# A change to a kernel

A Trainium2 kernel in raw Bass. Each change is traced through the code before it is run; then its result is given, and at the end why.

## The inputs

From the reference program:

~~~python
D_MODEL = 1024
BATCH = 1
SEQ = 256
DEPTH = 2
CHUNK = 64
BRANCH_W = 512
N_BRANCH = 3
EPS = 1e-6
SG_BLOCK = 128
SG_GROUPS = 4
SG_GROUP_W = BRANCH_W // SG_GROUPS
MLA_HEADS = 8
MLA_NOPE = 64
MLA_ROPE = 32
MLA_QK = MLA_NOPE + MLA_ROPE
MLA_V = 64
MLA_Q_RANK = 256
MLA_KV_RANK = 128
ROPE_THETA = 10000.0
Q_BLOCK = 128
GLA_HEADS = 4
GLA_DK = 64
GLA_DV = 128
GLA_GATE_RANK = 16
GLA_TAU = 16.0
SPLITS = (BRANCH_W, BRANCH_W, BRANCH_W,
          MLA_Q_RANK, MLA_KV_RANK, MLA_ROPE, MLA_HEADS * MLA_V,
          GLA_HEADS * GLA_DK, GLA_HEADS * GLA_DK, GLA_HEADS * GLA_DV,
          GLA_GATE_RANK, GLA_HEADS * GLA_DV,
          N_BRANCH * D_MODEL)
IN_COLS = sum(SPLITS)
DEPTH_2 = 1
HEAD_DIM = 64
GRID_W = 64
N_MEM = 256
NA_HEADS = 6
NA_WIN_ROWS = 8
NA_WIN_COLS = 16
ML_HEADS = 4
ML_CHUNK = 64
GDN_HEADS = 6
GDN_CHUNK = 64
CONV_K = 5
N_DIR = 2
XA_HEADS = 4
XA_HEAD_DIM = D_MODEL // XA_HEADS
D_FF = 4 * D_MODEL
NA_WIDTH = NA_HEADS * HEAD_DIM
def setup_inputs(seed=0):
    out = dict(first_inputs(seed))
    for name, value in second_inputs(seed + 1).items():
        if name != "x":
            out[name + "_2"] = value
    return out
def setup_inputs(seed=0):
    import zlib
    import numpy as np
    out = dict(_drawn_inputs(seed))
    spreads = {}
    factors = {'sg_ln_g': 8.0,
     'sg_ln_b': 8.0,
     'sg_b': 7.864,
     'mla_cq_g': 8.0,
     'mla_ckv_g': 8.0,
     'mla_q_g': 8.0,
     'mla_k_g': 8.0,
     'gla_o_g': 5.069,
     'norm_mix_w_2': 3.162,
     'na_rel_bias_2': 8.0,
     'ml_i_bias_2': 64.0,
     'ml_norm_w_2': 28.445,
     'gdn_norm_w_2': 8.0,
     'norm_xa_w_2': 8.0,
     'norm_mem_w_2': 8.0,
     'norm_ffn_w_2': 11.812,
     'norm_out_w_2': 8.13}
    for name, (base, spread) in spreads.items():
        noise = np.random.default_rng([zlib.crc32(name.encode()), seed]).standard_normal(out[name].shape)
        drawn = base * np.exp(spread * noise) if base else spread * noise
        out[name] = jnp.asarray(drawn.astype(out[name].dtype))
    for name, factor in factors.items():
        out[name] = (out[name] * factor).astype(out[name].dtype)
    return out
~~~

## The kernel

This version passes the check below. Parts that the changes do not touch are left out, as marked.

~~~python
from contextlib import ExitStack
import numpy as np
import concourse.bass as bass
from concourse import mybir
from concourse.alu_op_type import AluOpType as ALU
F32 = mybir.dt.float32
F32R = mybir.dt.float32r
I32 = mybir.dt.int32
I8 = mybir.dt.int8
ACT = mybir.ActivationFunctionType
X = mybir.AxisListType.X
P = 128
S = 256
T = S // P
D = 1024
KD = D // P
BANK = 512
EPS = 1e-6
NEG = -1e30
RSQRT_GUESS = 0x5F3759DF
DEPTH = 2
# ... lines 22 to 33 left out
NGATE = 6
# ... lines 35 to 42 left out
NH, HD, GW = 6, 64, 64
MLH = 4
# ... lines 45 to 55 left out
CHUNKS = 4
CHUNK_W = KD // CHUNKS * 528
RAW, RING_HI = 6, 4
LAYER_CHUNKS = CHUNKS * (len(SLOTS1) + NGATE + 3 + 2)
# ... lines 60 to 62 left out
def bc(ap, pos, n):
    dims = [list(d) for d in ap.ap]
    dims.insert(pos, [0, n])
    return bass.AP(tensor=ap.tensor, offset=ap.offset, ap=dims)
def build(nc, A, out):
    ctx = ExitStack()
    with ctx:
# ... lines 70 to 73 left out
        def ev(name):
            if name not in sems:
                sems[name] = ctx.enter_context(nc.semaphore(name))
            return sems[name]
# ... lines 78 to 85 left out
        xT = sb("xT", [P, KD, S])
        xn = sb("xn", [P, T * D])
        hT = sb("hT", [P, 2, KD, S], F32R)
# ... lines 89 to 117 left out
        psum = ctx.enter_context(nc.psum_tensor("psum", [P, 8, BANK], F32))
# ... lines 119 to 121 left out
            if len(shape) == 1:
                return ap
            names = "abcde"[:len(shape)]
            return ap.rearrange("p (%s) -> p %s" % (" ".join(names), " ".join(names)),
                                **dict(zip(names[1:], shape[1:])))
        proj = at(proj_all, 0, T, COL_GATE)
        gate = at(arena, 0, 3 * KD, S)
        RA, RB, RC, PB = 6144, 9216, 13312, 17408
        qk = at(arena, RA, T, 2 * MH, MQK)
        sc = at(arena, RA, 3, 1024)
        qkT = at(arena, RB, 2 * MH, S)
        pT = at(arena, RB, 3, MH, P)
        tmp = at(arena, RC, 3072)
        y0T = at(tmp, 1024, 4, S)
        mv = at(arena, RC + 3072, T, MH * NOPE)
        yT = at(arena_r, RB, 2, 2, 4, S)
        sgw = at(arena, PB, 4, P)
        sgwT = at(arena, PB + 512, 4, P)
        ln_g = at(arena, PB + 1024, 512)
        ln_b = at(arena, PB + 1536, 512)
        wuq = at(arena, PB + 2048, 2, MH * MQK)
        wukv = at(arena, PB + 3584, 1024)
        qk_g = at(arena, PB + 4608, 2, MQK)
        o_g = at(arena, PB + 4800, GDV)
        wgu = at(arena, PB + 4928, 256)
        rows = at(arena, PB + 5952, P)
        gate_rows = at(arena, 512, P)
        N_LAYER_DMA = 10
        N_ROWS_DMA = 10
        N_SECOND_DMA = 30
        merged = at(arena, RA, KD, S)
        x_sq = at(arena, RC, KD, S)
        sq_sum = at(arena, RC + 2048, S)
        gate_b = sb("gate_b", [P, 3 * KD * DEPTH])
        rx = sb("rx", [P, T])
        rx_more = sb("rx_more", [P, T])
        rx_row = sb("rx_row", [P, S])
        flag = sb("flag", [P, 1])
        ang, ang1, ang2 = at(arena, 0, T, HALF), at(arena, 0, T * HALF), at(arena, 64, T * HALF)
        cn = at(xn, 0, T, 384)
        cT = at(xn, 768, 3, S)
        glrT = at(xn, 0, S)
        gl_la = at(xn, 1024, T, 256)
        gl_b = at(xn, 1536, T, 256)
        gl_qk = at(arena, RA, T, 512)
        gl_ks = at(arena, RA + 1024, T, 256)
        gl_e = at(arena, RA + 1536, T, 256)
        gl_st = at(arena, RA + 2048, 3, 2, P)
        gl_e2 = at(xn, 512, T, 256)
        gl_qkT = at(arena, RB, 4, S)
        gl_att = at(arena, RB + 1024, T, 4, P)
        gl_o = at(arena, RC, T, 512)
        gl_sq = at(arena, RC + 1024, T, 512)
        proj2 = at(proj_all, 0, T, 2600)
        gd = at(proj_all, 5200, T, 1152)
        gd_th = at(arena, 6144, 9, S)
        nstrict = at(proj_all, 7504, 2, CH)
        first = at(proj_all, 7760, 2, 64)
        mirror = at(proj_all, 7888, P)
# ... lines 181 to 202 left out
        na_raw = at(arena, 17280, T, NH, S)
# ... lines 204 to 217 left out
        y2T = at(arena_r, 12288, 2, KD, S)
        xaT = at(arena_r, 0, 2, KD, S)
# ... lines 220 to 244 left out
        x_oT = at(arena_r, 14336, 2, KD, S)
        out_g = at(arena, 18432, D)
        xq_T = at(arena, 19456, KD, S)
# ... lines 248 to 287 left out
        lo_at = {}
        def w_cols(w, c0, n, more=False):
            rows_ = KD // CHUNKS
            for c in range(CHUNKS):
                src = w[c * rows_ * P:(c + 1) * rows_ * P, c0:c0 + n].rearrange("(k p) n -> p k n", p=P)
                if more:
                    i = len(chunks) - CHUNKS + c
                    parts, k, width = chunks[i]
                    chunks[i] = (parts + [(width, n, src)], k, width + n)
                else:
                    chunks.append(([(0, n, src)], rows_, n))
# ... lines 299 to 308 left out
        for l in range(DEPTH):
# ... lines 310 to 334 left out
            w_cols(A["w_ff1_2"][0], BANK * i, BANK)
        for i in range(8):
            w_rows(A["w_ff2_2"][0], 4 * P * i)
        block = ctx.enter_context(nc.Block())
        @block.tensor
        def _(pe):
            mm = nc.tensor.matmul
            turn_ = nc.tensor.transpose
            used = [0]
            x_parts = [0, 0]
            def take_chunk():
                c = used[0]
                used[0] += 1
                if x_parts[1]:
                    x_parts[0] += 2
                    x_parts[1] -= 1
                    pe.wait_ge(ev("xlo_ready"), x_parts[0])
                pe.wait_ge(ev("wlo_ready"), c + 1)
                return chunk_view(ring_hi, RING_HI, c), chunk_view(ring_lo, RAW, c)
            def chunk_used(m):
                m.then_inc(ev("chunk_used"), 1)
                made["chunk_used"] = made.get("chunk_used", 0) + 1
                release.append((ev("chunk_used"), made["chunk_used"]))
            def slot_done(name):
                release.append((bank_full[where[name][0]], where[name][1]))
            def split_mm(b, lhs, rhs, start, stop, **how):
                mm(b, lhs[0], rhs[0], start=start, stop=False, **how)
                mm(b, lhs[0], rhs[1], start=False, stop=False, **how)
                return mm(b, lhs[1], rhs[0], start=False, stop=stop, **how)
            def parts_of(x_, *where_):
                return [x_[(slice(None), z, *where_)] for z in range(2)]
            def squares_sum(i):
                def stage():
                    pe.wait_ge(ev("sq_sum_ready"), i + 1)
                    b = open_bank(pe, ("ms", i))
                    for t in range(T):
                        m = mm(b[:, t:t + 1], sq_sum[:, t * P:(t + 1) * P], ones[:, 0:1], start=True, stop=True)
                    filled(m, ("ms", i))
                return stage
            def rms_row(i):
                def stage():
                    pe.wait_ge(ev("rx_ready"), i + 1)
                    b = open_bank(pe, ("rx_row", i))
                    for t in range(T):
                        m = mm(b[:, t * P:(t + 1) * P], rx[:, t:t + 1].to_broadcast([P, P]), ident[:, :], start=True, stop=True)
                    filled(m, ("rx_row", i))
                return stage
            def hold(names):
                banks = [open_bank(pe, n) for n in names]
                held.update(where[n][0] for n in names)
                return banks
            def let_go(names):
                held.difference_update(where[n][0] for n in names)
            def run(steps, after={}):
                for c, _ in enumerate(steps):
                    if c in after:
                        after[c]()
            def cols_steps(tag, lhs, parts=1):
                names = [(*tag, t, q) for t in range(T) for q in range(parts)]
                banks = dict(zip(names, hold(names)))
                for c in range(CHUNKS):
                    w = take_chunk()
                    n = w[0].shape[2] // parts
                    for t in range(T):
                        for q in range(parts):
                            b = banks[(*tag, t, q)]
                            for j in range(KD // CHUNKS):
                                k = KD // CHUNKS * c + j
                                m = split_mm(b[:, 0:n], parts_of(lhs, k, slice(t * P, (t + 1) * P)),
                                            [z[:, j, q * n:(q + 1) * n] for z in w],
                                            start=(k == 0), stop=(k == KD - 1))
# ... lines 406 to 413 left out
            def gemm_cols(tag, lhs, parts=1, after={}):
                run(cols_steps(tag, lhs, parts), after)
            def gemm_rows(tag, lhs, parts, ready):
                banks = [open_bank(pe, (*tag, t, h)) for t in range(T) for h in range(2)]
                def product(k, w, t, h):
                    return split_mm(banks[2 * t + h], parts_of(lhs, k, slice(t * P, (t + 1) * P)),
                                    [z[:, 0, h * BANK:(h + 1) * BANK] for z in w], start=(k == 0), stop=(k == 4 * parts - 1))
                for part in range(parts - 1):
                    ready(part)
                    for k in range(4):
                        w = take_chunk()
                        for t in range(T):
                            for h in range(2):
                                m = product(4 * part + k, w, t, h)
                        chunk_used(m)
                ready(parts - 1)
                k0 = 4 * (parts - 1)
                last_ones = []
                for t in range(T):
                    for h in range(2):
                        for k in range(4):
                            if len(last_ones) == k:
                                last_ones.append(take_chunk())
                            m = product(k0 + k, last_ones[k], t, h)
                        filled(m, (*tag, t, h))
                for _ in range(4):
                    slot_done((*tag, 1, 1))
            def rows_T_steps(tag, rhs, n, ready, pair=2):
                names = [(*tag, g) for g in range(4)]
                banks = hold(names)
                def product(k, w, f):
                    m = split_mm(banks[f // 2][:, (f % 2) * S:(f % 2 + 1) * S], [z[:, 0, f * P:(f + 1) * P] for z in w],
                                 parts_of(rhs, k, slice(None)), start=(k == 0 and f % 2 == 0), stop=(k == n - 1),
                                 skip_group_check=True)
                    if k == n - 1 and f % 2:
                        filled(m, (*tag, f // 2))
                    return m
                for k in range(n - pair):
                    ready(k)
                    w = take_chunk()
                    for f in range(KD):
                        m = product(k, w, f)
                    chunk_used(m)
                    yield k
                ready(n - 1)
                last_ones = [take_chunk() for _ in range(pair)]
                for f in range(KD):
                    for i in range(pair):
                        product(n - pair + i, last_ones[i], f)
                for _ in range(pair):
                    slot_done((*tag, 3))
                let_go(names)
                yield n - pair
            def gemm_rows_T(tag, rhs, n, ready, pair=2):
                run(rows_T_steps(tag, rhs, n, ready, pair))
            def T_steps(tag, rhs, tiles=4):
                names = [(*tag, g) for g in range((tiles + 1) // 2)]
                banks = hold(names)
                for c in range(CHUNKS):
                    w = take_chunk()
                    for f in range(tiles):
                        b = banks[f // 2][:, (f % 2) * S:(f % 2 + 1) * S]
                        for j in range(KD // CHUNKS):
                            k = KD // CHUNKS * c + j
                            m = split_mm(b, [z[:, j, f * P:(f + 1) * P] for z in w], parts_of(rhs, k, slice(None)),
                                        start=(k == 0 and f % 2 == 0), stop=(k == KD - 1), skip_group_check=True)
                        if c == CHUNKS - 1 and (f % 2 or f == tiles - 1):
                            filled(m, (*tag, f // 2))
                    if c < CHUNKS - 1:
                        chunk_used(m)
                    else:
                        slot_done(names[-1])
                        let_go(names)
                    yield c
            def gemm_T(tag, rhs, tiles=4, after={}):
                run(T_steps(tag, rhs, tiles), after)
            pe.wait_ge(ev("ident_ready"), 1)
            pe.wait_ge(ev("norm_in"), 16)
            b = open_bank(pe, "norm_cols")
            filled(turn_(b[:, 0:R_MIX], rows[0:R_MIX, :], ident[0:R_MIX, 0:R_MIX]), "norm_cols")
            pe.wait_ge(ev("x_in"), 16 * T)
            for g in range(4):
                b = open_bank(pe, ("x0", g))
                for k in range(2):
                    for t in range(T):
                        c = t * D + (2 * g + k) * P
                        m = turn_(b[:, k * S + t * P:k * S + (t + 1) * P], xn[:, c:c + P], ident[:, :])
                filled(m, ("x0", g))
            for l in range(DEPTH):
                def p1(i, after={}):
                    gemm_cols(("p1", l, i), hT, parts=SLOTS1[i][2], after=after)
                def gates(i):
                    gemm_T(("gate", l, i), hT)
                x_parts[:] = [KD * l, CHUNKS]
# ... lines 508 to 576 left out
                for t in range(T):
                    b = pv[t]
                    for pr in range(MH // 2):
                        for k in range(t + 1):
                            for z in range(2):
                                h = 2 * pr + z
                                src = pT[:, 0, h, :] if t == 0 else pT[:, 1 + h // 4, 2 * (h % 4) + k, :]
                                m = mm(b[64 * z:64 * z + 64, pr * P:(pr + 1) * P], mv[:, k, h * NOPE:(h + 1) * NOPE], src,
# ... lines 585 to 649 left out
                for t in range(T):
                    b = open_bank(pe, ("go", l, t), 2)
                    for h in range(GH):
                        c = BANK * (h % 2) + (h // 2) * P
                        mm(b[:, c:c + P], gl_att[:, t, 2 * (h % 2) + h // 2, :], proj[:, t, COL_VC + h * P:COL_VC + (h + 1) * P],
                           start=(h < 2), stop=True, skip_group_check=True)
                    for pr in range(GH // 2):
                        for n in range(max(1, 2 * t), 2 * t + 2):
                            r = CH * (n % 2)
                            for z in range(2):
                                o, c = 64 * z, BANK * z + pr * P
                                m = mm(b[r:r + CH, c:c + P], gl_qkT[o:o + 64, pr, n * CH:(n + 1) * CH],
                                       gl_st[o:o + 64, n - 1, pr, :], start=False, stop=True, skip_group_check=True)
# ... lines 663 to 683 left out
                gemm_rows_T(("wo", l), hT, KD, lambda k: pe.wait_ge(ev("mlo_ready"), 4 * l + k // 2 + 1))
# ... lines 685 to 689 left out
            def chunk_pairs(tag, heads, n, lhs, rhs):
                banks = [open_bank(pe, (*tag, d)) for d in range(2)]
                for swap in range(2):
                    for h in range(heads):
                        for d in range(2):
                            r = CH * (d ^ swap)
                            q = slice(r, r + CH)
                            m = mm(banks[d][q, h * n:(h + 1) * n], lhs(d, h, q), rhs(d, h, q), start=True, stop=True)
# ... lines 698 to 704 left out
            x_parts[:] = [KD * 2, CHUNKS]
# ... lines 706 to 732 left out
            def memory_rows():
# ... lines 734 to 736 left out
                for q, src in enumerate((ml_g, ml_bl)):
                    for d in range(2):
                        for t in range(T):
                            c = ((q * 2 + d) * 2 + t) * P
                            m = turn_(b[0:MLH, c:c + P], src[:, t, d * 4:d * 4 + 4], ident[:, :])
# ... lines 742 to 753 left out
            def head_pairs(name, lhs, rhs):
                b = open_bank(pe, name, 2)
                for p in range(GNH // 2):
                    for r in (0, CH):
                        for z in range(2):
                            o, c = 64 * z, BANK * z + p * CH
                            m = mm(b[r:r + CH, c:c + CH], lhs(o, p, r), rhs(o, p, r), start=True, stop=True)
# ... lines 761 to 807 left out
            def crossed(tag, lhs, rhs, col):
                banks, done_ = [open_bank(pe, (*tag, z)) for z in range(2)], {}
                for p in range(GNH // 2):
                    for d in range(2):
                        o = col(d) * (GNH // 2 * CH) + p * CH
                        for c in range(2):
                            for odd in range(2):
                                row, to, z = lhs(c, odd)
                                m = mm(banks[z][CH * to:CH * to + CH, o:o + CH], rhs[0](c, odd, d, p, slice(CH * row, CH * row + CH)),
                                       rhs[1](c, odd, d, p, slice(CH * row, CH * row + CH)), start=True, stop=True)
                                done_[z] = m
                for z in range(2):
                    filled(done_[z], (*tag, z))
            def inverse_level(k):
                for t in range(T):
                    copied(pe, *[("inv0", t, z) if k == 1 else ("ty", k - 1, t, z) for z in range(2)])
                    if k == 1:
                        copied(pe, ("ao", t))
                    crossed(("tx", k, t), lambda c, odd: (c ^ odd, c, c ^ odd),
                            (lambda c, odd, d, p, q: gd_ao[q, t, d, p, :] if odd else gd_a[q, t, d, 2 * p, :],
                             lambda c, odd, d, p, q: gd_invT[q, t, c, 1 - d, p, :]), lambda d: d)
                for t in range(T):
                    copied(pe, ("tx", k, t, 0), ("tx", k, t, 1))
                    if k > 1:
                        copied(pe, ("tz", k - 1, t, 0), ("tz", k - 1, t, 1))
                    if k < 5:
                        crossed(("ty", k, t), lambda c, odd: (c, c ^ odd, c),
                                (lambda c, odd, d, p, q: gd_inv[q, t, d, 2 * p + odd, :],
                                 lambda c, odd, d, p, q: gd_x[q, t, c ^ odd, d, p, :]), lambda d: 1 - d)
                    chunk_pairs(("tz", k, t), GNH, CH, lambda d, h, q: gd_x[q, t, q.start // CH ^ h % 2, d, h // 2, :],
                                lambda d, h, q: gd_inv[q, t, d, h, :])
            def window_scores(t):
                banks = [open_bank(pe, ("nas", t, z), 2) for z in range(2)]
                for z in range(2):
                    mm(banks[z][:, 0:2 * S], mirror[:, :], na_raw[:, t, z:z + 3:2, :], start=True, stop=False, skip_group_check=True)
                    mm(banks[z][:, 2 * S:3 * S], mirror[:, :], na_raw[:, t, 4 + z, :], start=True, stop=False, skip_group_check=True)
                for r in range(3):
                    for z in range(2):
                        o = 64 * z
                        m = mm(banks[z][:, r * S:(r + 1) * S], na_T[o:o + 64, r, t * P:(t + 1) * P], na_T[o:o + 64, 3 + r, :],
                               start=False, stop=True, skip_group_check=True)
                        if r == 2:
                            filled(m, ("nas", t, z))
            def window_turns(t):
                pe.wait_ge(ev("nap_ready"), 6 * (t + 1))
                for q in range(3):
                    flat = na_s[t][:, :, :, :].rearrange("p z r n -> p (z r n)")
                    turns(("napT", t, q), [flat[:, (4 * q + k) * P:(4 * q + k + 1) * P] for k in range(4)])
            pe.wait_ge(ev("inv0_ready"), 1)
            for t in range(T):
                crossed(("inv0", t), lambda c, odd: (c, c ^ odd, c),
                        (lambda c, odd, d, p, q: gd_inv[q, t, d, 2 * p + odd, :], lambda c, odd, d, p, q: own_eye[q, :]), lambda d: 1 - d)
            banks, moved = [open_bank(pe, ("ao", t)) for t in range(T)], {}
            for swap in range(2):
                for d in range(2):
                    for p in range(GNH // 2):
                        for t in range(T):
                            r = CH * (t ^ swap)
                            o = (d * (GNH // 2) + p) * CH
                            m = mm(banks[t][CH - r:2 * CH - r, o:o + CH], own_eye[r:r + CH, :], gd_a[r:r + CH, t, d, 2 * p + 1, :],
                                   start=True, stop=True)
# ... lines 869 to 876 left out
            def memory_scores():
                copied(pe, ("mlT", 0), ("mlT", 1))
                for t in range(T):
                    b = open_bank(pe, ("mqk", t), 2)
                    for r in (0, CH):
                        for h in range(MLH):
                            o, c = 64 * (h % 2), BANK * (h % 2) + (h // 2) * CH
                            n = slice(t * P + r, t * P + r + CH)
# ... lines 885 to 923 left out
                    for z in range(2):
                        m = mm(b[64 * z:64 * z + 64, n * 6:n * 6 + 6], first[:, n % 2, :], gd_e[:, 2, n // 2, z::2], start=True, stop=True)
                filled(m, "gdec2")
            def delta_factors(t):
                copied(pe, ("tz", 5, t, 0), ("tz", 5, t, 1))
                pe.wait_ge(ev("gdv_ready"), 1)
                chunk_pairs(("gu2", t), GNH, CH, lambda d, h, q: gd_inv[q, t, d, h, :], lambda d, h, q: gd_vb[q, t, d, h, :])
                for d in range(2):
                    b = open_bank(pe, ("gw", t, d), 2)
                    for p in range(3):
                        for z in range(2):
                            for r in range(2):
                                q, c = slice(CH * r, CH * r + CH), BANK * r + p * CH
                                m = mm(b[64 * z:64 * z + 64, c:c + CH], gd_kbe[q, t, d, 2 * p + z, :],
                                       gd_inv[q, t, d, 2 * p + z, :], start=True, stop=True)
                    filled(m, ("gw", t, d))
            inverse_level(1)
            memory_turns(2, 3)
            memory_maxima()
            window_heads()
            copied(pe, *[("memT", g) for g in range(4)])
            keys = T_steps(("xk", 0), hT)
            next(keys)
            inverse_level(2)
            next(keys)
            inverse_level(3)
            memory_scores()
            memory_states()
            inverse_level(4)
            pe.wait_ge(ev("bias_ready"), 1)
            copied(pe, *[("naT", t, q) for t in range(T) for q in range(2)])
            window_scores(0)
            next(keys)
            memory_products(0)
            memory_products(1)
            inverse_level(5)
            window_scores(1)
            run(keys)
            held.update(where[("xk", 0, g)][0] for g in range(2))
            delta_decays()
            delta_factors(0)
            delta_factors(1)
            let_go([("xk", 0, g) for g in range(2)])
            window_turns(0)
            window_turns(1)
            for t in range(T):
                copied(pe, *[("napT", t, q) for q in range(3)])
                b = open_bank(pe, ("napv", t))
                for h in range(NH):
                    for k in range(2):
                        i = ((t * 2 + h % 2) * 3 + h // 2) * 2 + k
                        m = mm(b[:, h * HD:(h + 1) * HD], na_pT[:, i, :], proj2[:, k, 768 + h * HD:768 + (h + 1) * HD],
                               start=(k == 0), stop=(k == 1))
                filled(m, ("napv", t))
            copied(pe, *[(n, t, d) for n in ("gu2", "gw") for t in range(T) for d in range(2)])
            def state_read(j, d):
                n = j if d == 0 else 3 - j
                t, r = n // 2, CH * (n % 2)
                copied(pe, ("kv", j - 1, d))
# ... lines 983 to 1041 left out
            mixed = rows_T_steps(("wo2",), y2T, KD, lambda k: pe.wait_ge(ev("lo_made"), SPLITS1 * DEPTH + 2 * (1 + k // 3 if k < 5 else 3)))
# ... lines 1043 to 1047 left out
            x_parts[:] = [KD * 3, CHUNKS]
# ... lines 1049 to 1072 left out
            pe.wait_ge(ev("lo_made"), SPLITS1 * DEPTH + 6 + XH)
            gemm_rows_T(("wxo",), x_oT, KD, lambda k: None)
# ... lines 1075 to 1078 left out
            x_parts[:] = [KD * 4, CHUNKS]
# ... lines 1080 to 1085 left out
        def _(dve):
# ... lines 1087 to 1098 left out
            def weights_lo(n):
                for _ in range(n):
# ... lines 1101 to 1103 left out
                    V.tensor_tensor(chunk_view(ring_lo, RAW, c), chunk_view(ring, RAW, c), plain(chunk_view(ring_hi, RING_HI, c)),
                                    ALU.subtract).then_inc(ev("wlo_ready"), 1)
# ... lines 1106 to 1108 left out
            def residual_low(i, g, g0, dst_r=hT):
                for k in (2 * g, 2 * g + 1):
                    dve.wait_ge(ev("xhi_ready"), KD * i + k + 1)
                    v(V.scalar_tensor_tensor(out=dst_r[:, 1, k, :], in0=xT[:, k, :], scalar=cols[:, g0 + k:g0 + k + 1],
                                             in1=plain(dst_r[:, 0, k, :]), op0=ALU.mult, op1=ALU.subtract), "xlo_ready")
            def residual(i, tag, g0, between=(0, 0, 0, 0, 0), dst_r=hT):
                for g in range(5):
# ... lines 1116 to 1122 left out
                    if g:
                        for k in (2 * g - 2, 2 * g - 1):
                            dve.wait_ge(ev("xhi_ready"), KD * i + k + 1)
# ... lines 1126 to 1162 left out
            for l in range(DEPTH):
                if l == 0:
                    v(V.tensor_copy(cols[:, 0:R_MIX], full(dve, "norm_cols")[:, 0:R_MIX]), free("norm_cols"))
                if l:
                    weights_lo(2)
                    residual(l, ("wo", l - 1), R_NORM + KD * l)
# ... lines 1169 to 1252 left out
                for z in range(2):
                    to, of = slice(z * HALF, (z + 1) * HALF), slice((1 - z) * HALF, (2 - z) * HALF)
# ... lines 1255 to 1274 left out
                for j, (t, h0, hn) in enumerate(SC):
# ... lines 1276 to 1278 left out
                    v(V.memset(s3[0:CH, :, n - CH:n], NEG))
# ... lines 1280 to 1392 left out
                lo_at["second"] = lo_next[0]
# ... lines 1394 to 1397 left out
                def low_merged(q):
                    m = merged[:, 2 * q:2 * q + 2, :]
# ... lines 1400 to 1402 left out
                def branch_gated(i, q):
                    n = ("br", l, i, q)
                    c = KD * BRANCHES[i] + 2 * q
                    gt = gate[:, c:c + 2, :].rearrange("p a b -> p (a b)")
                    m = merged[:, 2 * q:2 * q + 2, :].rearrange("p a b -> p (a b)")
                    dve.wait_ge(ev("gate_ready"), 3 * KD * l + c + 2)
                    b = full(dve, n)
                    v(V.scalar_tensor_tensor(out=gt if i else m, in0=gt, scalar=1.0, in1=b, op0=ALU.add, op1=ALU.mult), free(n))
                def branch_added(i, q):
                    c = KD * BRANCHES[i] + 2 * q
                    gt = gate[:, c:c + 2, :].rearrange("p a b -> p (a b)")
                    m = merged[:, 2 * q:2 * q + 2, :].rearrange("p a b -> p (a b)")
# ... lines 1415 to 1438 left out
                lo_at["merged"] = lo_next[0]
            mix = DEPTH * LAYER_CHUNKS
# ... lines 1441 to 1449 left out
            def conv_taps(j):
                b, dst = gd_th[:, j, :], conv[:, j, :]
                dve.wait_ge(ev("tap_ready"), j + 1)
                for k in (0, 1, 3, 4):
                    o = k - 2
                    lo, hi = max(0, -o), S - max(0, o)
                    v(V.scalar_tensor_tensor(out=dst[:, lo:hi], in0=b[:, lo + o:hi + o], scalar=tap(k, j), in1=dst[:, lo:hi],
# ... lines 1457 to 1462 left out
            def gate_inputs():
                copied(dve, *[("p2", 0, t, q) for t in range(T) for q in range(2)])
                dve.wait_ge(ev("second_in"), 16 * N_SECOND_DMA)
# ... lines 1466 to 1504 left out
            def running_maxima():
                copied(dve, "mlrow")
                v(V.memset(ml_m[0:MLH, :, :], 0.0))
                for j in range(4):
                    for d in range(2):
                        n = j if d == 0 else 3 - j
                        src, dst = ml_row[0:MLH, 0, d, n * CH:(n + 1) * CH], ml_max[0:MLH, 0, d, n * CH:(n + 1) * CH]
                        if d:
                            src, dst = src[:, ::-1], dst[:, ::-1]
                        v(V.tensor_tensor_scan(dst, src, src, ml_m[0:MLH, d, j:j + 1], ALU.max, ALU.max))
                        e = n * CH + (0 if d else CH - 1)
                        v(V.tensor_tensor(ml_m[0:MLH, d, j + 1:j + 2], ml_max[0:MLH, 0, d, e:e + 1], ml_row[0:MLH, 1, d, e:e + 1], ALU.add))
                for q in range(2):
                    for d in range(2):
                        src = ml_m[0:MLH, d, q:q + 4]
                        if d:
                            src = src[:, ::-1]
                        dst = ml_max[0:MLH, 1 + q, d, :].rearrange("p (a b) -> p a b", a=4)
                        v(V.tensor_copy(dst, bc(src, 2, CH)), "mlm_ready" if (q, d) == (1, 1) else "dve")
# ... lines 1524 to 1539 left out
            def key_products(t):
                for d in range(2):
                    a3 = by_parity(gd_a[:, t, d, :, :])
                    v(V.tensor_tensor(a3, a3, two_banks(("kk", t, d)), ALU.mult), free(("kk", t, d)))
            def query_products(t):
                for d in range(2):
                    a3 = by_parity(gd_att[:, t, d, :, :])
                    v(V.tensor_tensor(a3, a3, two_banks(("kq", t)), ALU.mult), free(("kq", t)) if d else "dve")
# ... lines 1548 to 1616 left out
            def head_norm(src, heads, c0, gate_, name):
                dst = y2[:, :, c0:c0 + heads * HD]
                d4 = dst.rearrange("p t (h n) -> p t h n", h=heads)
                for t in range(T):
                    v(V.tensor_tensor(d4[:, t, :, :], src[:, t, 0, :, 0:HD], src[:, t, 1, :, 0:HD], ALU.add))
                sq = src[:, :, 0, :, 0:HD]
# ... lines 1623 to 1716 left out
            residual_sum(2, ("wo", DEPTH - 1), 0)
            residual_sum(2, ("wo", DEPTH - 1), 1)
            residual_low(2, 0, R_MIX)
            residual_sum(2, ("wo", DEPTH - 1), 2)
            residual_low(2, 1, R_MIX)
            residual_sum(2, ("wo", DEPTH - 1), 3)
# ... lines 1723 to 1934 left out
        def _(act):
# ... lines 1936 to 1963 left out
            def copy_out(name, dst, n, shape=None, scale=1.0, func=ACT.Copy, rows_=P, banks=1):
                b = full(act, name, banks)[0:rows_, 0:n]
# ... lines 1966 to 1969 left out
            for l in range(DEPTH):
# ... lines 1971 to 1976 left out
                def gates(i):
                    for g in range(2):
                        copied(act, ("gate", l, i, g))
                        for c in (4 * i + 2 * g, 4 * i + 2 * g + 1):
                            o = 3 * KD * l + c
                            a(AC(gate[:, c, :], gate[:, c, :], ACT.Tanh, scale=0.5, bias=gate_b[:, o:o + 1]), "gate_ready")
                if l:
                    weights_hi(2)
                    residual_hi(("wo", l - 1), R_NORM + KD * l, 0, 1, 2, 3)
# ... lines 1986 to 2049 left out
                for j in range(3):
                    copy_out(("sc", l, j), sc[:, j, :], 1024, scale=MQK ** -0.5, banks=2)
# ... lines 2052 to 2112 left out
                for q in range(4):
                    act.wait_ge(ev("merged_ready"), 4 * l + q + 1)
                    a(AC(hT[:, 0, 2 * q:2 * q + 2, :], merged[:, 2 * q:2 * q + 2, :], ACT.Copy, scale=0.5), "mhi_ready")
# ... lines 2116 to 2130 left out
            mix = DEPTH * LAYER_CHUNKS
# ... lines 2132 to 2134 left out
            residual_hi(("wo", DEPTH - 1), R_MIX, 0)
            residual_hi(("wo", DEPTH - 1), R_MIX, 1)
            residual_hi(("wo", DEPTH - 1), R_MIX, 2)
            hi_until(3)
            residual_hi(("wo", DEPTH - 1), R_MIX, 3)
# ... lines 2140 to 2158 left out
            act.wait_ge(ev("second_in"), 16 * N_SECOND_DMA)
# ... lines 2160 to 2216 left out
            copy_out("mlrow", ml_row[0:MLH, :, :, :].rearrange("p q d n -> p (q d n)"), 1024, rows_=MLH, banks=2)
# ... lines 2218 to 2373 left out
        def _(pool):
            G = nc.gpsimd
            def g(ins, name="pool"):
                done(pool, ins, name)
            pool.dma_start(posi[:, :], A["positions"].rearrange("a (t p) -> p (a t)", p=P),
                           allow_slow_non_contiguous=True).then_inc(ev("pos_in"), 16)
            g(G.memset(ones[:, :], 1.0))
            g(G.memset(ident[:, :], 0.0))
            g(G.affine_select(out=ident[:, :], in_=ident[:, :], compare_op=ALU.not_equal, fill=1.0, base=0,
                              pattern=[[-1, P]], channel_multiplier=1), "ident_ready")
            for i in range(HALF):
                f = np.float32(1.0) / np.power(np.float32(THETA), np.float32(i) * np.float32(2.0) / np.float32(ROPE))
                g(G.memset(freq[:, i:i + 1], float(np.float32(f))), "const_ready" if i == HALF - 1 else "pool")
            def masks():
                g(G.memset(blk[:, :], 0.0))
                for r in (0, CH):
                    g(G.memset(blk[r:r + CH, r:r + CH], 1.0))
                g(G.affine_select(out=causal[:, 0, :], in_=blk[:, :], compare_op=ALU.is_ge, fill=0.0, base=0,
                                  pattern=[[1, P]], channel_multiplier=-1))
                g(G.affine_select(out=causal[:, 1, :], in_=blk[:, :], compare_op=ALU.is_ge, fill=0.0, base=0,
                                  pattern=[[-1, P]], channel_multiplier=1))
                g(G.memset(sel[:, :, :], 0.0))
                g(G.affine_select(out=sel[:, :, :], in_=sel[:, :, :], compare_op=ALU.not_equal, fill=1.0, base=0,
                                  pattern=[[-1, MLH], [0, CH]], channel_multiplier=1))
                g(G.memset(level[:, :, :, :], 0), "const_ready")
            def levels():
                for k in range(6):
                    w = 2 ** k
                    for side in range(2):
                        low = side * w
                        for r in (0, CH):
                            m = level[r:r + CH, side, k, :].rearrange("p (b w) -> p b w", w=2 * w)
                            m = m[:, :, w:2 * w] if side == 0 else m[:, :, 0:w]
                            g(G.memset(m, 1))
                            g(G.affine_select(out=m, in_=m, compare_op=ALU.is_ge, fill=0.0, base=-low,
                                              pattern=[[-2 * w, CH // (2 * w)], [0, w]], channel_multiplier=1))
                            g(G.affine_select(out=m, in_=m, compare_op=ALU.is_ge, fill=0.0, base=low + w - 1,
                                              pattern=[[2 * w, CH // (2 * w)], [0, w]], channel_multiplier=-1),
                              "level_ready" if (k, side, r) == (5, 1, CH) else "pool")
            def layer_vectors(l):
                if l:
                    pool.wait_ge(ev("y2_ready"), l)
                for dst, src in ((sgw, A["sg_w"][l].rearrange("g i j -> i g j")),
                                 (ln_g, across(A["sg_ln_g"][l], 512)),
                                 (ln_b, across(A["sg_ln_b"][l], 512)),
                                 (wuq, A["mla_w_uq"][l].rearrange("(k p) n -> p k n", p=P)),
                                 (wukv, A["mla_w_ukv"][l]),
                                 (qk_g[:, 0, :], across(A["mla_q_g"][l], MQK)),
                                 (qk_g[:, 1, :], across(A["mla_k_g"][l], MQK)),
                                 (o_g, across(A["gla_o_g"][l], GDV)),
                                 (wgu[0:GRANK, :], A["gla_w_gate"][l]),
                                 (wgu[GRANK:GRANK + 1, :], A["gla_b_gate"][l:l + 1, :])):
                    pool.dma_start(dst, src).then_inc(ev("layer_in"), 16)
            def second_vectors():
                pool.wait_ge(ev("y2_ready"), DEPTH)
                for dst, src in ((ml_w, across(A["ml_norm_w_2"][0], 256)), (gd_w, across(A["gdn_norm_w_2"][0], 384)),
                                 (if_b[:, 0:8], across(A["ml_i_bias_2"][0], 8)), (if_b[:, 8:16], across(A["ml_f_bias_2"][0], 8)),
                                 (dt_b, across(A["gdn_dt_bias_2"][0], 12)), (a_log, across(A["gdn_a_log_2"][0], 12))):
                    pool.dma_start(dst, src).then_inc(ev("second_in"), 16)
            bias_step = [0]
            def relative_bias(t):
                bias = A["na_rel_bias_2"]
                rows_n, cols_n = bias.shape[2], bias.shape[3]
                for rl in range(2):
                    for h in range(NH):
                        if h % 2 == 0:
                            bias_step[0] += 1
                            pool.wait_ge(ev("wlo_ready"), lo_at["second"] + bias_step[0])
                        off = h * rows_n * cols_n + (7 - 2 * t - rl) * cols_n + 15 - 63
                        src = bass.AP(tensor=bias.tensor, offset=bias.offset + off, ap=[[1, 64], [cols_n, 4], [1, GW]])
                        dst = na_raw[64 * rl:64 * rl + 64, t, h, :].rearrange("p (a b) -> p a b", a=4)
                        pool.dma_start(dst, src).then_inc(ev("second_in"), 16)
            def memory():
                pool.wait_ge(ev("y2_ready"), DEPTH)
                pool.dma_start(mem, A["mem_2"][0].rearrange("(t p) d -> p t d", p=P)).then_inc(ev("mem_in"), 16)
            def window_mask():
                pool.wait_ge(ev("second_in"), 16 * N_SECOND_DMA)
                pool.wait_ge(ev("wlo_ready"), lo_at["merged"] - 2)
                for r in range(2):
                    a3 = na_raw[64 * r:64 * r + 64, :, :, :].rearrange("p t h (a b) -> p (t h a) b", b=GW)
                    lo, hi = a3[:, :, 0:48], a3[:, :, 16:64]
                    g(G.affine_select(out=lo, in_=lo, compare_op=ALU.is_ge, fill=NEG, base=8 - 63, pattern=[[0, 48], [1, 48]],
                                      channel_multiplier=1))
                    g(G.affine_select(out=hi, in_=hi, compare_op=ALU.is_ge, fill=NEG, base=7 - 16 + 63, pattern=[[0, 48], [-1, 48]],
                                      channel_multiplier=-1), "bias_ready" if r else "pool")
            masks()
            layer_vectors(0)
            levels()
            for l in range(1, DEPTH):
                layer_vectors(l)
            second_vectors()
            for t in range(T):
                relative_bias(t)
            memory()
            window_mask()
            copied(pool, *[("wo", DEPTH - 1, g) for g in range(4)])
            g(G.memset(mirror, 0.0))
            for r in range(2):
                m64 = mirror[:, 64 * r:64 * r + 64]
                g(G.affine_select(out=m64, in_=m64, compare_op=ALU.not_equal, fill=1.0, base=-63 - 64 * r,
                                  pattern=[[1, 64]], channel_multiplier=1))
            for r in (0, CH):
                q = slice(r, r + CH)
                g(G.tensor_copy(own_eye[q, :], ident[q, q]))
                for d in range(2):
                    g(G.tensor_copy(own[q, d, :], causal[q, d, q]))
                    g(G.tensor_tensor(nstrict[q, d, :], ident[q, q], causal[q, d, q], ALU.subtract))
            g(G.memset(first[:, :, :], 0.0))
            for r in range(2):
                g(G.memset(first[64 * r:64 * r + 1, r, :], 1.0), "second_const" if r else "pool")
            pool.wait_ge(ev("mixed_ready"), 1)
            pool.dma_start(out_g, across(A["norm_out_w_2"], D)).then_inc(ev("tail_in"), 16)
        @block.sync
        def _(sp_):
            for t in range(T):
                sp_.dma_start(xn[:, t * D:(t + 1) * D], A["x"][0, t * P:(t + 1) * P, :]).then_inc(ev("x_in"), 16)
            for c, (parts, _, _) in enumerate(chunks):
                if c == RAW:
                    for r0, row_src in ((R_MIX, A["norm_mix_w_2"].rearrange("l (k p) -> (l k) p", p=P)),
                                    (R_XA, A["norm_xa_w_2"].rearrange("l (k p) -> (l k) p", p=P)),
                                    (R_MEM, A["norm_mem_w_2"].rearrange("l (k p) -> (l k) p", p=P)),
                                    (R_FFN, A["norm_ffn_w_2"].rearrange("l (k p) -> (l k) p", p=P)),
                                    (R_CQ, A["mla_cq_g"].rearrange("l (k p) -> (l k) p", p=P)),
                                    (R_CKV, A["mla_ckv_g"]),
                                    (R_SGB, A["sg_b"].rearrange("l g p -> (l g) p")),
                                    (R_CONV, A["gdn_conv_w_2"][0].rearrange("k (j p) -> (k j) p", p=P))):
                        sp_.dma_start(rows[r0:r0 + row_src.shape[0], :], row_src).then_inc(ev("rows_in"), 16)
                    for l in range(DEPTH):
                        sp_.dma_start(gate_rows[3 * KD * l:3 * KD * (l + 1), :],
                                      A["b_gate"][l].rearrange("(a n) -> a n", n=P)).then_inc(ev("rows_in"), 16)
                if c >= RAW:
                    sp_.wait_ge(*release[c - RAW])
                for w0, w, src in parts:
                    sp_.dma_start(chunk_view(ring, RAW, c)[:, :, w0:w0 + w], src).then_inc(ev(f"raw_full{c % RAW}"), 16)
            for t in range(T):
                sp_.wait_ge(ev("out_ready"), t + 1)
                sp_.dma_start(out[0, t * P:(t + 1) * P, t * BANK:(t + 1) * BANK], final[:, t, t, :]).then_inc(ev("stored"), 16)
            sp_.wait_ge(ev("stored"), 16 * 2 * T)
_INS = ['x', 'positions', 'norm_g', 'w_in', 'b_gate', 'sg_ln_g', 'sg_ln_b', 'sg_w', 'sg_b', 'mla_cq_g', 'mla_ckv_g',
# ... lines 2513 to 2531 left out
~~~

## The check

Each version is built for the chip and then run in the instruction-level simulator with its race detector on. The run must end, and the outputs must be finite and agree with the reference within bounds. A version can fail by a data race, a semaphore race, a deadlock, NaN or inf, wrong values, a read of memory that it has not written, or a refusal by the build. The simulator fills memory that was never written with NaN and refuses most reads of bytes that still belong to an earlier tile.

## Change 1, to the kernel above

~~~diff
--- before.py
+++ after.py
@@ -361,6 +361,11 @@
                 mm(b, lhs[0], rhs[0], start=start, stop=False, **how)
                 mm(b, lhs[0], rhs[1], start=False, stop=False, **how)
                 return mm(b, lhs[1], rhs[0], start=False, stop=stop, **how)
+            def wide_mm(b, lhs, x_, k, start, stop):
+                if k == 0:
+                    return split_mm(b, lhs, parts_of(x_, k, slice(None)), start, stop, skip_group_check=True)
+                mm(bc(b, 1, 2), lhs[0], x_[:, :, k, :], start=False, stop=False, skip_group_check=True)
+                return mm(b, lhs[1], x_[:, 0, k, :], start=False, stop=stop, skip_group_check=True)
             def parts_of(x_, *where_):
                 return [x_[(slice(None), z, *where_)] for z in range(2)]
             def squares_sum(i):
@@ -442,9 +447,8 @@
                 names = [(*tag, g) for g in range(4)]
                 banks = hold(names)
                 def product(k, w, f):
-                    m = split_mm(banks[f // 2][:, (f % 2) * S:(f % 2 + 1) * S], [z[:, 0, f * P:(f + 1) * P] for z in w],
-                                 parts_of(rhs, k, slice(None)), start=(k == 0 and f % 2 == 0), stop=(k == n - 1),
-                                 skip_group_check=True)
+                    m = wide_mm(banks[f // 2][:, (f % 2) * S:(f % 2 + 1) * S], [z[:, 0, f * P:(f + 1) * P] for z in w],
+                                rhs, k, start=(k == 0 and f % 2 == 0), stop=(k == n - 1))
                     if k == n - 1 and f % 2:
                         filled(m, (*tag, f // 2))
                     return m
@@ -475,8 +479,8 @@
                         b = banks[f // 2][:, (f % 2) * S:(f % 2 + 1) * S]
                         for j in range(KD // CHUNKS):
                             k = KD // CHUNKS * c + j
-                            m = split_mm(b, [z[:, j, f * P:(f + 1) * P] for z in w], parts_of(rhs, k, slice(None)),
-                                        start=(k == 0 and f % 2 == 0), stop=(k == KD - 1), skip_group_check=True)
+                            m = wide_mm(b, [z[:, j, f * P:(f + 1) * P] for z in w], rhs, k,
+                                        start=(k == 0 and f % 2 == 0), stop=(k == KD - 1))
                         if c == CHUNKS - 1 and (f % 2 or f == tiles - 1):
                             filled(m, (*tag, f // 2))
                     if c < CHUNKS - 1:
~~~

### Trace

1. Hunks, in order.
 - Hunk 1 adds `wide_mm(b, lhs, x_, k, start, stop)`. At `k == 0` it calls `split_mm`. Otherwise it issues two matmuls, the first writing `bc(b, 1, 2)` from `x_[:, :, k, :]`.
 - Hunk 2 changes `product` in `rows_T_steps` to use `wide_mm` on a 256-column half of one of four held banks.
 - Hunk 3 changes `T_steps` in the same way, on up to `(tiles + 1) // 2` banks.
 - No semaphore, pool, buffer or wait line changes.

2. Names. `wide_mm` uses `parts_of`, which is defined after it in the same function. Is the name bound when called? The first call comes from `gates` or `gemm_rows_T` inside the layer loop, after all these `def` lines have run. `mm` and `split_mm` are above it, and `bc` is at module level. All names resolve.

3. Shapes. The old moving operands were `x_[:, z, k, :]` for z = 0, 1, each [128, 256]. The new one is `x_[:, :, k, :]`. For `hT = sb("hT", [P, 2, KD, S], F32R)` that is [128, 2, 256], with steps 2048 and 1 along the partition, so it reads z=0 then z=1 for tile k. `y2T`, `xaT` and `x_oT` are declared `2, KD, S`, giving the same shape. The two old slices are exactly covered.

4. Moving-operand limit. 2 × 256 = 512 columns. The Trainium skill's TensorE page gives a moving maximum of 128×512 for all dtypes, so the operand is exactly at the limit and legal. The stationary operand is still 128×128.

5. Output pattern. `bc` inserts `[0, n]` at position 1, so `b` with dims [partition, 128], [1, 256] becomes [partition, 128], [0, 2], [1, 256]. Its shape is [128, 2, 256], equal to the moving shape. Does it leave the bank? The furthest element is still column (f % 2)·256 + 255, at most 511, so it stays inside one 2 KiB bank. The partition dim is untouched.

6. Does naming each PSUM element twice lose one addend? Columns 0..255 of the stream carry hi·hi and columns 256..511 carry hi·lo, both aimed at the same 256 words. The skill's PSUM page says a matmul without `first_mm` adds where the written bit is set, element by element. TensorE streams one column per cycle, so the second visit to a word is 256 columns after the first. By that rule both products are added. The skill does not give a case with a repeated PSUM destination. Its warning about repeated destinations concerns DMA writes, whose path is a different one. If a model gathers, adds and scatters the whole output at once, the first addend would be lost. The printed rule is per element, which favours accumulation, but this is the open risk.

7. Are the bits set before the first wide call? Take f = 0, k = 0: `start` is true, `split_mm` clears bank 0's bits, overwrites columns 0..255 and sets their bits. The next two narrow matmuls add. For f = 1, k = 0, `start` is false; bits of 256..511 were cleared by f = 0, so the first narrow matmul overwrites and sets them. Then k = 1 is wide with `start=False`, and all 256 bits are set. Had k = 0 been wide with `start` true, both visits would overwrite; the line `if k == 0:` closes that.

8. Middle trip in `T_steps`: c = 2, j = 1 gives k = 5. Wide: w_hi·(x_hi, x_lo); narrow: w_lo·x_hi, `stop` false. These are the same three products as `split_mm`. Last trip: c = 3, j = 1, k = 7, and the narrow matmul carries `stop=True` and is returned.

9. `rows_T_steps`, with n = 8 and pair = 2. k = 0..5 run in the first loop over all f. Then f = 0..7 each run k = 6 and 7. The k = 0 sweep visits f in order 0, 1, 2, and so on, so each even f clears its bank before the odd half is written. In the later per-f order no `start` occurs, so no bank is cleared mid-sum. Even with n = 2, f even would precede f odd within one bank.

10. Completion signal. `filled(m, ...)` and `chunk_used(m)` attach to the returned matmul, which is the last of its group as before. The TensorE page says matmuls complete in program order, so that increment covers the wide one too.

11. Is the low half ready when the wide matmul reads it? In `take_chunk`, `pe.wait_ge(ev("xlo_ready"), x_parts[0])` with `x_parts[0] += 2` precedes each chunk's two k tiles, for example base 0: 2, 4, 6, 8 when `x_parts` starts at `[KD * l, CHUNKS]` with l = 0. The old code read the low tile within the same k after the same wait. For `y2T`, `ready(k)` runs before the chunk is taken, and for the last pair `ready(n - 1)` covers k = 6 and 7. Reading lo one instruction earlier crosses no wait.

12. Does merging alter readers of PSUM? Consumers take banks through `full` after `filled`, and both product orders end on the same matmul. The same bank is written by the same engine with one row tile, so no new collision pairing arises.

13. Numerics. The order per element stays hi·hi, then hi·lo, then lo·hi, all in fp32 accumulation. No rounding change is visible.

14. Weighing. Names, shapes, bank bounds, bit state, readiness and completion all close. The riskiest new access is `mm(bc(b, 1, 2), ...)`, which visits each word twice. It is closed by the per-element add rule together with the `if k == 0:` line, though the doubled destination is not directly documented. If it failed, the likeliest form would be wrong values from a lost hi·hi term. The forecast leans to a pass.

Verdict before the run: it passes the check (chance of passing: 60 in 100).

### Result

The version was refused by the build.

~~~text
AssertionError: Matmult output 0 (psum): the access pattern [[4096, 128], [0, 2], [1, 256]] ([step, count] pairs, steps in elements) names some elements more than once. No semaphore wait can go between two writes of one instruction, and bass does not define which of them stays (an accumulating DMA loses additions). Name each element once, or split the instruction into several, each waiting for the one before to complete.
  line 493, in gemm_T: run(T_steps(tag, rhs, tiles), after)
  line 394, in run: for c, _ in enumerate(steps):
  line 482, in T_steps: m = wide_mm(b, [z[:, j, f * P:(f + 1) * P] for z in w], rhs, k,
  line 367, in wide_mm: mm(bc(b, 1, 2), lhs[0], x_[:, :, k, :], start=False, stop=False, skip_group_check=True)
~~~

## Why change 1 failed

Another version passed the same check. Against the failing version (the hunks that bear on the fault; 6 others are left out):

~~~diff
--- before.py
+++ after.py
@@ -361,11 +362,6 @@
                 mm(b, lhs[0], rhs[0], start=start, stop=False, **how)
                 mm(b, lhs[0], rhs[1], start=False, stop=False, **how)
                 return mm(b, lhs[1], rhs[0], start=False, stop=stop, **how)
-            def wide_mm(b, lhs, x_, k, start, stop):
-                if k == 0:
-                    return split_mm(b, lhs, parts_of(x_, k, slice(None)), start, stop, skip_group_check=True)
-                mm(bc(b, 1, 2), lhs[0], x_[:, :, k, :], start=False, stop=False, skip_group_check=True)
-                return mm(b, lhs[1], x_[:, 0, k, :], start=False, stop=stop, skip_group_check=True)
             def parts_of(x_, *where_):
                 return [x_[(slice(None), z, *where_)] for z in range(2)]
             def squares_sum(i):
@@ -447,8 +443,9 @@
                 names = [(*tag, g) for g in range(4)]
                 banks = hold(names)
                 def product(k, w, f):
-                    m = wide_mm(banks[f // 2][:, (f % 2) * S:(f % 2 + 1) * S], [z[:, 0, f * P:(f + 1) * P] for z in w],
-                                rhs, k, start=(k == 0 and f % 2 == 0), stop=(k == n - 1))
+                    m = split_mm(banks[f // 2][:, (f % 2) * S:(f % 2 + 1) * S], [z[:, 0, f * P:(f + 1) * P] for z in w],
+                                 parts_of(rhs, k, slice(None)), start=(k == 0 and f % 2 == 0), stop=(k == n - 1),
+                                 skip_group_check=True)
                     if k == n - 1 and f % 2:
                         filled(m, (*tag, f // 2))
                     return m
@@ -479,8 +476,8 @@
                         b = banks[f // 2][:, (f % 2) * S:(f % 2 + 1) * S]
                         for j in range(KD // CHUNKS):
                             k = KD // CHUNKS * c + j
-                            m = wide_mm(b, [z[:, j, f * P:(f + 1) * P] for z in w], rhs, k,
-                                        start=(k == 0 and f % 2 == 0), stop=(k == KD - 1))
+                            m = split_mm(b, [z[:, j, f * P:(f + 1) * P] for z in w], parts_of(rhs, k, slice(None)),
+                                        start=(k == 0 and f % 2 == 0), stop=(k == KD - 1), skip_group_check=True)
                         if c == CHUNKS - 1 and (f % 2 or f == tiles - 1):
                             filled(m, (*tag, f // 2))
                     if c < CHUNKS - 1:
~~~

The rule comes from the message: an access pattern used as an output may not name an element more than once. `wide_mm` breaks it in `mm(bc(b, 1, 2), lhs[0], x_[:, :, k, :], ...)`. `bc` runs `dims.insert(pos, [0, n])`, so a 256-column half of a bank, [4096, 128], [1, 256], becomes [[4096, 128], [0, 2], [1, 256]]. The step of 0 with count 2 names each of the 256 words per partition twice, once for the hi·hi product and once for hi·lo. The builder asserts on "Matmult output 0 (psum)".

The call is reached through `gemm_T`, `run` and `T_steps`. Under `if k == 0:` the narrow `split_mm` is used, so the first refused instruction is likely the one for k = 1, f = 0 of the first `gemm_T`; the message does not print k or f.

The repair deletes `wide_mm` and puts `split_mm` back in `product` and in `T_steps`. Each matmul again names each output word once, and the hi·hi and hi·lo products are added by two successive instructions. That removes the cause; it does not silence the check. The failing version differs from the kernel printed first only in these lines.

On a chip. The build refuses this version, so no program exists and nothing reaches a chip.

The trace in hindsight. Step 6 went wrong. It found the repeated output, concluded that "both products are added", and inferred from the PSUM page's per-element rule that one instruction may visit a word twice. That rule speaks of accumulating onto what is already in PSUM; it does not say that an output pattern may repeat an element. The step asked only whether an addend is lost, never whether the builder accepts a zero-step output.

Step 5 had the deciding pattern, [partition, 128], [0, 2], [1, 256], but tested only its shape and the bank's end. The printed `bc` shows the zero step before any run, and here it is used on a destination.

Step 14 calls the access "closed by the per-element add rule together with the `if k == 0:` line". That line only sets the bits beforehand; it does not make the pattern legal. Its fallback, wrong values, was also the wrong class.

The counts in steps 3, 4, 7 and 8 hold: 512 moving columns, start only at k = 0 with even f, and the same three products.

To carry over. When a change passes a broadcast view (a step of 0 with a count above 1) to an instruction as its output, check that the pattern names each element once; the builder refuses a matmul output that does not, even when accumulation is intended.
